# A change to a kernel

A Trainium2 kernel in raw Bass. Each change is traced through the code before it is run; then its result is given, and at the end why.

## The inputs

From the reference program:

~~~python
D_MODEL = 1024
BATCH = 1
SEQ = 1024
DEPTH = 2
N_MIXERS = 2
HEAD_DIM_A = 64
DIL_GROUPS = ((128, 1), (512, 4), (2048, 16))
HEADS_PER_GROUP_A = 6
N_HEADS_A = HEADS_PER_GROUP_A * len(DIL_GROUPS)
WIDTH_A = N_HEADS_A * HEAD_DIM_A
N_BUCKETS = 32
T5_MAX_DISTANCE = 1024
N_HEADS_B = 16
QK_NOPE_DIM = 64
QK_ROPE_DIM = 32
V_HEAD_DIM = 64
Q_LORA_RANK = 256
KV_LORA_RANK = 128
WIDTH_B = N_HEADS_B * V_HEAD_DIM
IN_B = Q_LORA_RANK + KV_LORA_RANK + QK_ROPE_DIM + WIDTH_B
ROPE_THETA = 10000.0
Q_BLOCK = 128
DEPTH_A = (DEPTH + N_MIXERS - 1) // N_MIXERS
DEPTH_B = DEPTH // N_MIXERS
DEEPNORM_ALPHA = (2.0 * DEPTH) ** 0.25
DEEPNORM_BETA = (8.0 * DEPTH) ** -0.25
LN_EPS = 1e-5
RMS_EPS = 1e-6
NEG_INF = -1e30
DA_HEADS = 4
DA_QK_DIM = 64
DA_V_DIM = 2 * DA_QK_DIM
DA_ROT_DIM = DA_QK_DIM // 4
ROPE_THETA_2 = 500000.0
RET_HEADS = 4
RET_QK_DIM = 32
RET_V_DIM = 2 * RET_QK_DIM
RET_THETA = 10000.0
RET_CHUNK = 128
POOL_GROUPS = 4
POOL_DIM = 64
IN_WIDTH = 2560
D_FF = 2816
def setup_inputs(seed=0):
    out = dict(first_inputs(seed))
    for name, value in second_inputs(seed + 1).items():
        if name != "x":
            out[name + "_2"] = value
    return out
def setup_inputs(seed=0):
    import zlib
    import numpy as np
    out = dict(_drawn_inputs(seed))
    spreads = {}
    factors = {'rel_bias': 8.0, 'ada_b': 8.0, 'b_q_norm': 8.0, 'b_w_uq': 7.866, 'b_kv_norm': 8.0}
    for name, (base, spread) in spreads.items():
        noise = np.random.default_rng([zlib.crc32(name.encode()), seed]).standard_normal(out[name].shape)
        drawn = base * np.exp(spread * noise) if base else spread * noise
        out[name] = __import__('jax').numpy.asarray(drawn.astype(out[name].dtype))
    for name, factor in factors.items():
        out[name] = (out[name] * factor).astype(out[name].dtype)
    return out
~~~

## The kernel

This version passes the check below. Parts that the changes do not touch are left out, as marked.

~~~python
import math
from contextlib import ExitStack
import numpy as np
import concourse.bass as bass
from concourse import mybir
F32 = mybir.dt.float32
F32R = mybir.dt.float32r
BF16 = mybir.dt.bfloat16
ALU = mybir.AluOpType
ACT = mybir.ActivationFunctionType
AXX = mybir.AxisListType.X
ALPHA = 4.0 ** 0.25
NS = 11
MASKED = -8e30
def host_constants():
# ... lines 16 to 40 left out
    by8 = np.arange(1024).reshape(128, 8).T.reshape(1024)
    c["k_rope8"] = np.ascontiguousarray(np.stack([natural(co[by8]), natural(si[by8])], 2))
    tab = np.ones((128, 1024), f)
    tab[64:80], tab[80:96] = co.T, co.T
    tab[96:112], tab[112:128] = -si.T, si.T
# ... lines 46 to 74 left out
        self.program, self.of = None, {}
    def up(self, name, key=None, by=1):
        assert self.of.setdefault(name, self.program) == self.program, (name, self.of[name], self.program)
        self.n[name] = self.n.get(name, 0) + by
        self.value[name, key] = self.n[name]
        return self.sems.get(name), by
    def also(self, name, key):
        self.value[name, key] = self.n[name]
    def at(self, name, key=None):
        return (name, self.value[name, key]) if self.emitting else (name, self.value.get((name, key), 0))
# ... lines 85 to 87 left out
    def then_inc(self, sem, by):
        return self
# ... lines 90 to 92 left out
    def wait_ge(self, name, value):
        if self.passed.get(name, 0) < value:
            self.passed[name] = value
            if self.e is not None:
                self.e.wait_ge(self.sig.sems[name], value)
# ... lines 98 to 101 left out
    def activation(self, *a, **k):
        return self.none if self.e is None else self.e.activation(*a, **k)
    def tensor_copy(self, *a):
        return self.none if self.e is None else self.e.tensor_copy(*a)
    def tensor_tensor(self, *a):
        return self.none if self.e is None else self.e.tensor_tensor(*a)
# ... lines 108 to 124 left out
        return self.none if self.e is None else self.e.memset(*a)
    def dma_start(self, *a):
        return self.none if self.e is None else self.e.dma_start(*a)
class Banks:
# ... lines 129 to 135 stand in the diff
        self.begin()
    def begin(self):
        self.next, self.holds, self.before = {}, {}, {}
    def take(self, key, ring):
        r = self.RINGS[ring]
        n = self.next.get(ring, 0)
        self.next[ring] = n + 1
        b = r[n % len(r)]
        self.before[key] = [self.holds[x] for x in b if x in self.holds]
        for x in b:
            self.holds[x] = key
        self.bank[key] = b[0]
        return b[0]
    def freed(self, key):
        return [self.sig.at(self.owner.get(k, "evac_a"), k) for k in self.before[key]]
    def of(self, key):
        return self.bank[key]
# ... lines 153 to 192 left out
class Kernel:
    def __init__(self, nc, I, out):
        self.nc, self.I, self.out = nc, I, out
        self.S = Signals()
        self.B = Banks(self.S)
# ... lines 198 to 202 left out
    def layout(self):
# ... lines 204 to 213 left out
        self.whi = self.place("whi", [128, NS, 512], F32R, off)
        off += NS * 2048
        self.wlo = self.place("wlo", [128, NS, 512], F32R, off)
        self.wst = self.place("wst", [128, NS, 512], F32, off)
        off += NS * 2048
# ... lines 219 to 236 left out
        self.gate = [m.new("g0", [128, 1024]), None]
        self.msh, self.msc = m.new("sh", [128, 1024]), m.new("sc", [128, 1024])
        self.gate[1] = m.new("g1", [128, 1024])
# ... lines 240 to 353 left out
        self.ua, self.ub = r.new("ua", [128, 1026]), r.new("ub", [128, 1026])
# ... lines 355 to 357 left out
        self.m5 = self.tfi[:, 3, half(1)]
        self.m1, self.u2, self.u3 = self.tfi[:, 8, 512:1024], self.tfl[:, 8, 0:512], self.tfl[:, 8, 512:1024]
# ... lines 360 to 376 left out
            self.ps = ctx.enter_context(self.nc.psum_tensor("ps", [128, 8, 512], F32))
# ... lines 378 to 411 left out
        self.S.program = program
# ... lines 413 to 490 left out
    def slot(self, key):
        return self.W[key] % NS
    def split(self, pool, key):
        s, w = self.slot(key), self.wide[key]
        pool.wait_ge(*self.S.at(f"w{s}", key))
        pool.tensor_copy(self.whi[:, s, 0:w], self.wst[:, s, 0:w]).then_inc(*self.S.up("w_hi", key))
        pool.wait_ge(*self.S.at("w_hi", key))
        pool.tensor_tensor(self.wlo[:, s, 0:w], self.wst[:, s, 0:w], self.whi[:, s, 0:w],
                           ALU.subtract).then_inc(*self.S.up("w_lo", key))
    def pe_tiles(self, pe, st, nk, items, nb, ring, terms, wkey, ready, kready=None, after=None, amid=None):
        S, B = self.S, self.B
        sizes = nb if isinstance(nb, tuple) else (nb,) * -(-len(items) // nb)
        for g, size in enumerate(sizes):
            q = sum(sizes[:g])
            group = items[q:q + size]
            end = q + size >= len(items)
            for it in group:
                B.take((st, it), ring if isinstance(ring, str) else ring[g])
            for k in range(nk):
                key = wkey(k)
                if amid is not None:
                    amid(g, k)
                for it in group:
                    b = B.of((st, it))
                    out, three = terms(it, k, self.slot(key), b)
                    pe.wait_ge(*S.at("w_lo", key))
                    if kready is not None:
                        pe.wait_ge(*kready(k, it))
                    if k == 0:
                        for event in B.freed((st, it)):
                            pe.wait_ge(*event)
                        for event in ready(it):
                            pe.wait_ge(*event)
                    for n, (x, y) in enumerate(three):
                        ins = pe.matmul(out, x, y, start=(k == 0 and n == 0), stop=(k == nk - 1 and n == 2))
                    if k == nk - 1:
                        ins.then_inc(*S.up("tile", (st, it)))
                        if end and it == group[-1]:
                            S.also("tile", ("w", key))
                    elif end and it == group[-1]:
                        ins.then_inc(*S.up("tile", ("w", key)))
            if after is not None:
                after(g)
# ... lines 534 to 555 left out
    def act_hi(self, act, key, kt, n, j, after=()):
# ... lines 557 to 560 left out
        act.activation(self.thi[:, kt:kt + n, blk(j)], src, ACT.Copy).then_inc(*self.S.up("hi", key))
# ... lines 562 to 569 left out
        S, B, ps = self.S, self.B, self.ps
# ... lines 571 to 601 left out
    def act_start(self, q):
        S, I = self.S, self.I
# ... lines 604 to 616 left out
        for h in range(2):
            for which in range(2):
                key = ("row", h, which)
                q.wait_ge(*S.at("tile", key))
                q.activation(self.mrow[0:1, half(2 * h + which)], self.ps[0:1, self.B.of(key), :],
                             ACT.Copy).then_inc(*self.B.free(key, "evac_a"))
            for k in range(4 * h, 4 * h + 4):
                q.wait_ge(*S.at("x_mod", k))
                q.activation(self.thi[:, k, :], self.xT[:, k, :], ACT.Copy).then_inc(*S.up("hi", ("x", k)))
        q.dma_start(self.gate[0][:], I["ada_b"][0, 2048:3072].partition_broadcast(128)).then_inc(*S.up("ld_ada", 0, 16))
    def dve_start(self, q):
        S, B, ps = self.S, self.B, self.ps
# ... lines 629 to 642 left out
        for h in range(2):
            for which in range(2):
# ... lines 645 to 647 left out
                q.stt(o, ps[:, B.of(col), 0:4], float(which), o, ALU.add, ALU.add).then_inc(*B.free(col, "evac_v"))
            q.wait_ge(*B.done(col))
            for k in range(4 * h, 4 * h + 4):
                x = self.xT[:, k, :]
                q.tensor_scalar(x, x, self.mc[:, 8 + k:9 + k], self.mc[:, k:k + 1], ALU.mult,
                                ALU.add).then_inc(*S.up("x_mod", k))
# ... lines 654 to 663 left out
        S, B = self.S, self.B
        key = ("ada", layer, which, h)
# ... lines 666 to 676 left out
    def dve_ada(self, q, layer, which, h):
        S, B = self.S, self.B
        key = ("ada", layer, which, h)
# ... lines 680 to 682 left out
        q.stt(o, self.ps[:, B.of(key), :], 1.0 if which == 1 else 0.0, o, ALU.add, ALU.add).then_inc(*B.free(key, "evac_v"))
# ... lines 684 to 709 left out
        S, I = self.S, self.I
# ... lines 711 to 730 left out
        S, B = self.S, self.B
# ... lines 732 to 739 left out
    def dve_second(self, q, n):
        S, B = self.S, self.B
# ... lines 742 to 744 left out
        q.stt(row, self.ps[0:1, B.of(("ar", n)), :], 1.0 if n // 2 == 1 else 0.0, row, ALU.add, ALU.add).then_inc(
            *B.free(("ar", n), "evac_v"))
    def pool_dilated(self, q):
        S = self.S
# ... lines 749 to 758 left out
    def pe_dilated(self, q, g):
        S, B, ps = self.S, self.B, self.ps
        ready = lambda it: [S.at("lo", ("x", 7))]
# ... lines 762 to 863 left out
        S = self.S
# ... lines 865 to 875 left out
        S = self.S
# ... lines 877 to 904 left out
    def act_dilated(self, q, g):
        S, B, ps = self.S, self.B, self.ps
# ... lines 907 to 911 left out
        for it in items_T(3, 4):
            key = (("aq", g), it)
            q.wait_ge(*S.at("tile", key))
            q.activation(*self.scatter_T(self.aq, g, *it, B.of(key)), ACT.Copy).then_inc(*B.free(key, "evac_a"))
        for k in range(8) if g else ():
# ... lines 917 to 919 left out
            q.activation(*self.sorted_plane(self.thi, g, k), ACT.Copy).then_inc(*S.up("perm_hi", (g, k)))
# ... lines 921 to 970 left out
    def act_values(self, q, g, t):
        key = (("av", g), t)
# ... lines 973 to 975 left out
        q.activation(self.av[:, t % 5, :], self.ps[:, self.B.of(key), 0:384], ACT.Copy).then_inc(*self.B.free(key, "evac_a"))
    def copy_pt(self, q, g, u):
        S, B, ps = self.S, self.B, self.ps
        key = ("at", g, u)
# ... lines 980 to 993 left out
    def dve_dilated(self, q, g):
        S, B, ps = self.S, self.B, self.ps
        if g == 0:
# ... lines 997 to 999 left out
            for n in range(3):
                q.wait_ge(*S.at("tile", ("tb", n)))
                q.stt(self.mk[:, n, :], ps[0:6, B.of(("tb", n)), :], 8.0, self.mk[:, n, :], ALU.mult,
                      ALU.add).then_inc(*B.free(("tb", n), "evac_v"))
# ... lines 1004 to 1015 left out
        for i in range(48 + 4):
            if i < 48:
# ... lines 1018 to 1034 left out
                q.tensor_tensor_reduce(self.sb[i % 3][:, 0:w], ps[:, B.of(key), 0:w], bv, -0.125, 3.0e38, ALU.add, ALU.min,
# ... lines 1036 to 1040 left out
            if i > 0 and i % 6 == 0:
# ... lines 1042 to 1044 left out
                q.tensor_scalar(a, a, 1.0, None, ALU.add).then_inc(*S.up("v_seq"))
# ... lines 1046 to 1049 left out
            if 3 <= i < 51 and (i - 3) % 6 == 5:
# ... lines 1051 to 1055 left out
                if g == 2:
                    if j >= 3:
                        q.wait_ge(*S.at("turned", ("T", "y", j - 3, 2)))
# ... lines 1059 to 1064 left out
    def act_y_load(self, q, j):
        if j:
            q.wait_ge(*self.S.at("turned", ("T", "y", j - 1, 1)))
# ... lines 1068 to 1073 left out
        S = self.S
# ... lines 1075 to 1083 left out
    def act_y_hi(self, q, j, n):
        self.act_hi(q, ("T", "y", j, n), *self.TURNS[n], j)
    def dve_combine(self, q, i):
        S = self.S
        def tt(o, a, b, op, key=None):
# ... lines 1089 to 1105 left out
        if (i - 8) % 6 == 0 and 0 <= j < 8:
# ... lines 1107 to 1110 left out
            tt(m, t[:, 0], t[:, 1], ALU.add)
            tt(m, m, t[:, 2], ALU.add)
# ... lines 1113 to 1123 left out
    def dve_y_lo(self, q, j, n):
        self.dve_lo(q, ("T", "y", j, n), *self.TURNS[n], j)
    def act_last_rows(self, q):
        S = self.S
# ... lines 1128 to 1130 left out
        for n, d in enumerate((self.msh, self.msc, self.gate[1])):
# ... lines 1132 to 1136 left out
    EARLY = {"a": 2, "b": 3, "m": 3, "f": 3}
# ... lines 1138 to 1152 left out
    def following(self, st):
        if st == "a":
            return [("lat", k) for k in range(8)]
# ... lines 1156 to 1162 stand in the diff
            for k in self.out_order(st):
                if st != "b" or 8 * h + k > 10:
                    self.split(q, ("wo", st, h, k))
        for key in self.following(st)[:self.EARLY[self.kind(st)]]:
            self.split(q, key)
        for t in range(8 + self.TAIL[self.kind(st)]):
            for j, n in self.rows_at(st, t):
                self.pool_row(q, st, j, n)
            if st == "b":
                for k in self.BETWEEN.get(t, ()):
                    self.split(q, ("c", 0, 3, k))
    def out_ready(self, st, j):
        if st == "a":
            return [self.B.done(("T", "y", j, 2))]
# ... lines 1177 to 1181 left out
    def pe_out(self, q, st):
# ... lines 1183 to 1198 left out
        for h in range(2):
# ... lines 1200 to 1203 left out
            self.pe_tiles(q, ("out", st, h), nk, list(range(8)), 1 if h else 4, "proj",
# ... lines 1205 to 1209 left out
    def pe_row(self, q, st, j, n, last=False):
        if n == self.TAIL[self.kind(st)] and (st != "b" or j < 3 or last):
            r = self.rows[st]
            h = r["hb"][j % len(r["hb"])]
            for i in range(2):
                self.pe_turn(q, ("T", st, j, i), [h[:, blk(4 * i + k)] for k in range(4)],
                             "tq" if self.kind(st) == "m" and j >= 5 else "tr4",
# ... lines 1217 to 1239 left out
    def act_row(self, q, st, j, n):
        S, r, kind = self.S, self.rows[st], self.kind(st)
        z = r["z"][:, j, :]
        if n == self.TAIL[kind]:
            for i in range(2):
                self.act_hi(q, ("T", st, j, i), 4 * i, 4, j)
            if st != "a" or j < 5:
                self.act_store(q, st, j)
            if kind == "f" and j + 5 < 8:
                q.wait_ge(*S.at("turned", ("T", st, j, 1)))
# ... lines 1250 to 1282 left out
        S = self.S
# ... lines 1284 to 1286 left out
    def act_out(self, q, st):
        S, I, r, kind = self.S, self.I, self.rows[st], self.kind(st)
        if kind == "a":
            q.wait_ge(*S.at("y_scaled", 7))
            q.wait_ge(*S.at("turned", ("T", "y", 7, 2)))
# ... lines 1292 to 1303 left out
        if kind == "m":
            q.dma_start(self.tfi[:, 8, 0:176], I["conv"][st[1]]).then_inc(*S.up("ld_conv", st[1], 16))
        for h in range(2):
            for t in range(8):
                if kind == "m":
                    key = (("out", st, h), t)
                    q.wait_ge(*S.at("tile", key))
                    q.activation(r["z"][:, t, half(h)], self.ps[:, self.B.of(key), :], ACT.Copy).then_inc(
# ... lines 1312 to 1318 left out
    def dve_row(self, q, st, j, n):
        S, r, kind = self.S, self.rows[st], self.kind(st)
# ... lines 1321 to 1327 left out
        if kind in "ab" and n == 0:
            q.wait_ge(*self.B.done((("out", st, 1), j)))
            q.wait_ge(*S.at(xrs, (st, j)))
            q.stt(z, xr, ALPHA, z, ALU.mult, ALU.add).then_inc(*S.up("row_x", (st, j)))
# ... lines 1332 to 1342 left out
        elif kind == "a" and n == 2:
            if j in self.POOL_SCALES:
                q.wait_ge(*S.at("row_m", (st, j)))
            else:
                q.wait_ge(*S.at("row_norm", (st, j)))
                if j >= 3:
                    q.wait_ge(*S.at("turned", ("T", st, j - 3, 1)))
                q.tensor_tensor(h, z, self.msc[:], ALU.mult).then_inc(*S.up("row_mv2", (st, j)))
                q.wait_ge(*S.at("row_mv2", (st, j)))
            q.tensor_tensor(h, h, self.msh[:], ALU.add).then_inc(*S.up("row_h", (st, j)))
        elif (kind == "b" and n == 4) or (kind in "mf" and st != ("f", 1) and n == 2):
# ... lines 1354 to 1357 left out
            if j >= 3 and kind != "f":
                q.wait_ge(*S.at("turned", ("T", st, j - 3, 1)))
            q.stt(h, z, self.stat(j, 19), r["gpre"][:], ALU.mult, ALU.mult).then_inc(*S.up("row_h", (st, j)))
        elif kind in "mf" and n == 1:
# ... lines 1362 to 1368 left out
            q.tensor_tensor(z, z, xr, ALU.add).then_inc(*S.up("row_z", (st, j)))
            q.wait_ge(*S.at("row_z", (st, j)))
    def dve_out(self, q, st):
        S, r, kind = self.S, self.rows[st], self.kind(st)
# ... lines 1373 to 1393 left out
    def pool_row(self, q, st, j, n):
        S, r, kind = self.S, self.rows[st], self.kind(st)
        z, h = r["z"][:, j, :], r["hb"][j % len(r["hb"])]
        if kind == "a" and n == 2 and j in self.POOL_SCALES:
            q.wait_ge(*S.at("row_norm", (st, j)))
            q.wait_ge(*S.at("mod_a"))
            if j >= 3:
                q.wait_ge(*S.at("turned", ("T", st, j - 3, 1)))
            q.tensor_tensor(h, z, self.msc[:], ALU.mult).then_inc(*S.up("row_m", (st, j)))
        elif (kind == "a" and n == 3) or (kind == "b" and n == 2):
# ... lines 1404 to 1409 left out
            q.tensor_tensor(z, z, r["g2"][:], ALU.add).then_inc(*S.up("row_zp", (st, j)))
    def tails(self, fn, q, st, rows=None):
# ... lines 1412 to 1427 left out
    def pe_latent(self, q):
        S = self.S
# ... lines 1430 to 1432 left out
        ready = lambda j: [self.T_ready("a", j)]
# ... lines 1434 to 1447 left out
    def act_latent(self, q):
        S, B, I, ps = self.S, self.B, self.I, self.ps
        def evac(j):
            q.wait_ge(*S.at("tile", ("lat", j)))
            q.activation(self.lat[:, j, 0:416], ps[:, B.of(("lat", j)), 0:416], ACT.Copy).then_inc(*B.free(("lat", j), "evac_a"))
# ... lines 1453 to 1461 left out
        def out(j):
# ... lines 1463 to 1471 left out
            q.activation(self.ckh[:, 0, blk(j)], ps[:, b, 256:384], ACT.Copy).then_inc(*S.up("hi", ("lt", j)))
# ... lines 1473 to 1507 left out
        S, B, ps = self.S, self.B, self.ps
# ... lines 1509 to 1545 left out
        S = self.S
# ... lines 1547 to 1569 left out
        S = self.S
# ... lines 1571 to 1616 left out
        S, B = self.S, self.B
        w = ("head", h)
        s = self.slot(w)
        key = ("piece", h, what, hf)
# ... lines 1621 to 1649 left out
    def act_piece(self, q, h, what, hf):
        S, B = self.S, self.B
        key, x, r = ("piece", h, what, hf), h % 2, half(hf)
        p = self.ps[:, B.of(key), :]
        if what == "q":
# ... lines 1655 to 1657 left out
            q.activation(self.qh[x][:, r], self.qs[:], ACT.Copy).then_inc(*S.up("hi", key))
        elif what == "k":
# ... lines 1660 to 1662 left out
            q.activation(self.kh[x][0:64, r], p[0:64, :], ACT.Copy).then_inc(*S.up("hi", key))
# ... lines 1664 to 1672 left out
        S, B = self.S, self.B
        key, x, r = ("piece", h, what, hf), h % 2, half(hf)
# ... lines 1675 to 1696 left out
        key, x, r = ("piece", h, "q", hf), h % 2, half(hf)
# ... lines 1698 to 1701 left out
        S, B, ps = self.S, self.B, self.ps
# ... lines 1703 to 1748 left out
    def act_heads(self, q):
        S, B, ps = self.S, self.B, self.ps
# ... lines 1751 to 1754 left out
        for i in range(128 + 4):
            if i % 2 == 1:
                self.act_head_exp(q, i - 1)
            if i >= 5 and i % 2 == 1:
# ... lines 1759 to 1763 left out
                q.activation(o, ps[r:r + 64, B.of(("bo", p)), :], ACT.Copy).then_inc(*S.up("b_half", p))
            if 3 <= i < 131:
# ... lines 1766 to 1768 left out
                for n in range(2):
                    key = ("bt", u, n)
                    q.wait_ge(*S.at("turned", key))
                    q.activation(self.pth[n][:, :, u % 2 * 128:u % 2 * 128 + 128],
                                 ps[:, B.of(key), :].rearrange("p (a b) -> p a b", a=4), ACT.Copy).then_inc(*S.up("hi", key))
# ... lines 1774 to 1778 left out
        for kt, hf in self.Y_ORDER:
            q.wait_ge(*S.at("b_y", 4 * (2 * kt + 1) + 3))
            q.wait_ge(*S.at("qk", ("b", 127)) if kt < 4 else S.at("turned", ("bt", 127, 1)) if kt < 7 else S.at("pv", ("b", 59)))
            q.activation(self.thi[:, kt, half(hf)], self.tfl[:, kt, half(hf)], ACT.Copy).then_inc(*S.up("hi", ("by", kt, hf)))
    def act_head_exp(self, q, u):
        S, B = self.S, self.B
# ... lines 1785 to 1795 left out
    def dve_heads(self, q):
        S, B, ps = self.S, self.B, self.ps
        for p in self.first_pieces():
            self.dve_piece(q, *p)
        for i in range(128 + 4):
            if i >= 5 and i % 2 == 1:
# ... lines 1802 to 1804 left out
                q.tensor_tensor(o[:, 0:256], ps[r, B.of(("bo", p)), 0:256], o[:, 0:256], ALU.add).then_inc(
# ... lines 1806 to 1829 left out
        for kt, hf in self.Y_ORDER:
# ... lines 1831 to 1833 left out
    def sp_mix(self, sp, l):
        S, win, prev = self.S, self.I["w_in_2"][l], self.before_mix(l)
        for i, n in enumerate(self.PARTS):
# ... lines 1837 to 1841 left out
            if i == 1:
                self.rows_stored(sp, l)
                sp.wait_ge(*S.at("turned", ("T", prev, 7, 1)))
# ... lines 1845 to 1861 left out
        S = self.S
# ... lines 1863 to 1871 left out
    def pe_mix(self, q, l):
        S, B = self.S, self.B
        prev = self.before_mix(l)
        ready = lambda j: [self.T_ready(prev, j)]
# ... lines 1876 to 1899 left out
    def act_mix(self, q, l):
        S, B, I, ps = self.S, self.B, self.I, self.ps
        prev = self.before_mix(l)
        def evac(n, j, dst):
            key = (("c", l, n), j)
            q.wait_ge(*S.at("tile", key))
            q.activation(dst, ps[:, B.of(key), 0:dst.shape[-1]], ACT.Copy).then_inc(*B.free(key, "evac_a"))
# ... lines 1907 to 1920 left out
        for n in self.PARTS:
# ... lines 1922 to 1956 left out
            if n == 5:
                for m, hf in items_T(2, 4):
                    key = (("c", l, 5), (m, hf))
                    q.wait_ge(*S.at("tile", key))
                    q.activation(self.pu[:, m, 16 + hf * 512:16 + hf * 512 + 512], ps[:, B.of(key), :], ACT.Copy).then_inc(
# ... lines 1962 to 1964 left out
    def dve_mix(self, q, l):
        S, B = self.S, self.B
# ... lines 1967 to 1985 left out
        q.wait_ge(*S.at("turned", ("T", prev, 7, 1)))
# ... lines 1987 to 2012 left out
        S, B = self.S, self.B
        key = ("lam", l)
# ... lines 2015 to 2021 left out
        S, t = self.S, self.lamt
# ... lines 2023 to 2026 left out
    def dve_lam_sum(self, q, l):
        S, B, t = self.S, self.B, self.lamt
# ... lines 2029 to 2031 left out
        q.tensor_scalar(t[:, 2:3], t[:, 2:3], -(0.8 - 0.6 * math.exp(-0.3 * l)), None, ALU.add).then_inc(*S.up("lam", l))
# ... lines 2033 to 2037 left out
        S, I = self.S, self.I
# ... lines 2039 to 2069 left out
        S, B, ps = self.S, self.B, self.ps
# ... lines 2071 to 2101 left out
        S, B, ps = self.S, self.B, self.ps
# ... lines 2103 to 2126 left out
    def act_diff(self, q, l):
        S, B, ps = self.S, self.B, self.ps
        for i in range(3, 32 + 4):
            if i < 32:
                self.act_exp(q, l, i)
            if i in self.WINDOWS:
# ... lines 2133 to 2136 left out
                q.activation(self.thi[:, 6 + m, half(hf)], ps[:, B.of(key), :], ACT.Copy, scale=self.psc[:, m:m + 1]).then_inc(
# ... lines 2138 to 2144 left out
            if 3 <= i < 35:
# ... lines 2146 to 2152 left out
                q.activation(self.aT[u % 2][:, 0:w], ps[:, B.of(key), 0:w], ACT.Copy).then_inc(*B.free(key, "evac_a"))
            if 4 <= i < 36:
# ... lines 2155 to 2159 left out
                q.activation(self.co[:, j, h, :], ps[:, B.of(key), 0:128], ACT.Copy, scale=self.cstat(u, 6)).then_inc(
# ... lines 2161 to 2172 left out
        S, B, ps = self.S, self.B, self.ps
# ... lines 2174 to 2188 left out
    def act_diff_hi(self, q, l, h):
        for n in range(2):
# ... lines 2191 to 2193 left out
            q.activation(self.thi[:, h, half(n)], self.ps[:, self.B.of(key), :], ACT.Copy, scale=self.sgm).then_inc(
                *self.S.up("hi", key))
    def dve_diff(self, q, l):
        S, B, ps = self.S, self.B, self.ps
        for i in range(32 + 4):
# ... lines 2199 to 2224 left out
            if 1 <= i < 33:
# ... lines 2226 to 2235 left out
                q.stt(a, self.p2[u % 2][:, 0:w], self.cstat(u, 7), a, ALU.mult, ALU.add).then_inc(*S.up("c_mix", (l, u)))
# ... lines 2237 to 2254 left out
        S = self.S
# ... lines 2256 to 2268 left out
    def pe_retention(self, q, l, i, step):
        S, B, ps = self.S, self.B, self.ps
# ... lines 2271 to 2280 left out
        else:
# ... lines 2282 to 2296 left out
            if i < 7:
                key = ("ru", l, i)
                b = B.take(key, "o2")
# ... lines 2300 to 2304 left out
    def act_retention(self, q, l, i, step):
        S, B, ps = self.S, self.B, self.ps
        a = i % 2
        if step == 0:
# ... lines 2309 to 2313 left out
            q.activation(self.rkt[a][:], ps[:, b, 128:256], ACT.Copy)
            for h in range(4):
                r = slice(32 * h, 32 * h + 32)
                ins = q.activation(self.qb[a][r, blk(h)], ps[r, b, 0:128], ACT.Copy)
            ins.then_inc(*S.up("ret_q", (l, i)))
        elif step == 2:
            q.wait_ge(*S.at("tile", ("ru", l, i) if i < 7 else ("ro", l, i)))
            q.activation(self.on[i], ps[:, B.of(("ro", l, i)), 0:256], ACT.Copy).then_inc(*B.free(("ro", l, i), "evac_a"))
    def dve_retention(self, q, l, i, step):
        S, B, ps = self.S, self.B, self.ps
# ... lines 2324 to 2338 left out
        else:
            if i < 7:
# ... lines 2341 to 2348 left out
                q.stt(self.state[1 - a][:], self.state[a][:], self.cd[:, 0:1], self.um[:], ALU.mult, ALU.add).then_inc(
# ... lines 2350 to 2357 left out
            step_done(q.tensor_reduce(mu, o, AXX, ALU.add))
# ... lines 2359 to 2361 left out
            q.tensor_reduce(self.vs[:, i * 4:i * 4 + 4], sq, AXX, ALU.add).then_inc(*S.up("ret_var", (l, i)))
    def pool_ret_scale(self, q, l):
        S = self.S
# ... lines 2365 to 2371 left out
    def pool_windows(self, q, l):
        S = self.S
# ... lines 2374 to 2379 left out
        for m in range(2):
# ... lines 2381 to 2385 left out
            op(q.tensor_tensor(wa[:, 16:1040], u[:, 16:1040], u[:, 15:1039], ALU.add))
            if m == 0:
                q.tensor_tensor(wb[64:128, 16:1040], wa[64:128, 16:1040], wa[64:128, 14:1038], ALU.add)
                op(q.tensor_copy(wb[0:64, 16:1040], wa[0:64, 16:1040]))
            else:
                op(q.tensor_tensor(wb[:, 16:1040], wa[:, 16:1040], wa[:, 14:1038], ALU.add))
                op(q.tensor_tensor(wa[:, 16:1040], wb[:, 16:1040], wb[:, 12:1036], ALU.add))
                q.tensor_tensor(wb[64:128, 16:1040], wa[64:128, 16:1040], wa[64:128, 8:1032], ALU.add)
# ... lines 2394 to 2398 left out
    def pe_window(self, q, l, m, hf):
        S, B = self.S, self.B
        key = ("win", l, m, hf)
        b = B.take(key, "o2")
        for event in B.freed(key):
            q.wait_ge(*event)
        q.wait_ge(*S.at("windows", (l, m)))
        q.wait_ge(*S.at("ld_pw", l))
# ... lines 2407 to 2412 stand in the diff
    LOADED = ["A22", "S3", "A11", "A12"]
    def wslot(self, s):
        if s < NS:
# ... lines 2416 to 2452 stand in the diff
                    for event in self.up_free(l, m, role):
                        sp.wait_ge(*event)
                row = 512 if role in ("A12", "A22") else 0
                col = 128 * m + (2816 if role in ("S3", "A22") else 0)
# ... lines 2457 to 2464 stand in the diff
        self.sp_hidden(sp, l, 20)
        for n in range(4):
            self.sp_features(sp, l, n)
# ... lines 2468 to 2471 left out
        for n in range(7, 44):
            if n == 8:
                self.sp_hidden(sp, l, 21)
# ... lines 2475 to 2480 left out
    def sp_hidden(self, sp, l, m):
        sp.wait_ge(*self.S.at("g_mul", (l, m)))
        sp.dma_start(self.d_h[l][m], self.tb[:]).then_inc(*self.S.up("st_h", (l, m), 16))
    def sp_down(self, sp, l, e):
        S = self.S
        k, h = e // 2 % 22, e % 2
        if e < 14:
            m, r = 20 + e // 7, self.PRODUCTS[e % 7][0]
            sp.wait_ge(*S.at("tile", (("u7", l, m), r)))
# ... lines 2490 to 2493 left out
    def sp_features(self, sp, l, n):
        S = self.S
        if n < 8:
            sp.wait_ge(*S.at("tile", (("u7", l, 21), "S2" if n < 4 else "S4")))
# ... lines 2498 to 2502 left out
    def split_slot(self, pool, s, key, hi=True):
        h, lo, raw = self.wslot(s)
        if hi:
            pool.tensor_copy(h, raw).then_inc(*self.S.up("w_hi", key))
            pool.wait_ge(*self.S.at("w_hi", key))
# ... lines 2508 to 2514 stand in the diff
        for name, a in (("T1", 0), ("T4", 4)):
            for j in range(4):
                q.wait_ge(*self.T_ready(("m", l), j))
                q.wait_ge(*S.at(f"st{j}", ("m", l)))
# ... lines 2519 to 2525 stand in the diff
                if role[0] == "A":
                    q.wait_ge(*S.at(f"w{s}", key))
                    q.wait_ge(*S.at("u_sum", (l, m, "S4")))
# ... lines 2529 to 2536 left out
        if l == 0:
            for key in self.following(("f", 0))[:self.EARLY["f"]]:
                self.split(q, key)
    def up_operand(self, name, k):
        if name[0] == "T":
# ... lines 2542 to 2544 left out
    def pe_mlp(self, q, l):
        S, B, ps = self.S, self.B, self.ps
        def ready(it):
            return [self.T_ready(("m", l), 4 * it[1] + 3)]
        def plain(it, k, s, b):
            c, r = slice(256 * (k % 2) + 128 * it[0], 256 * (k % 2) + 128 * it[0] + 128), half(it[1])
            return ps[:, b, :], ((self.whi[:, s, c], self.thi[:, k, r]), (self.whi[:, s, c], self.tlo[:, k, r]),
                                 (self.wlo[:, s, c], self.thi[:, k, r]))
        for hf in range(2):
            for m in range(2):
# ... lines 2555 to 2579 stand in the diff
                (xh, xl), w = self.up_operand(x, k), blk(k)
                for n, (a, c) in enumerate(((hi[:, w], xh), (hi[:, w], xl), (lo[:, w], xh))):
                    ins = q.matmul(self.ps[:, bank, :], a, c, start=(b not in begun and k == 0 and n == 0),
                                   stop=(k == 3 and n == 2), skip_group_check=True)
            ins.then_inc(*S.up("tile", (("u7", l, m), role)))
            begun.add(b)
    STAGED = 18
    def pe_down(self, q, l):
        S, B, ps = self.S, self.B, self.ps
        for p in range(2):
            group = range(4 * p, 4 * p + 4)
            for j in group:
                for h in range(2):
                    B.take((("fin", l), j, h), "dn")
# ... lines 2594 to 2636 left out
    def act_mlp(self, q, l):
        S, B, I, ps = self.S, self.B, self.I, self.ps
        st = ("f", l)
        def first(m, hf):
            for s, (u, t) in enumerate(((self.ua, self.ta), (self.ub, self.tb))):
                key = (("up", l, m), (s, hf))
                tile = 22 * s + m
                q.wait_ge(*S.at("tile", key))
                if m:
                    q.wait_ge(*S.at("conv", (l, m - 1, s)))
                    q.wait_ge(*S.at("st_h" if s else "g_mul", (l, m - 1)))
                q.wait_ge(*S.at("u_zero", l))
                q.wait_ge(*S.at("ld_conv", l))
                q.activation(u[:, 2 + hf * 512:514 + hf * 512], ps[:, B.of(key), :], ACT.Copy)
                q.activation(t[:, half(hf)], ps[:, B.of(key), :], ACT.Identity, scale=self.cw[:, 2, tile:tile + 1],
                             bias=self.cbi[:, tile:tile + 1]).then_inc(*B.free(key, "evac_a"))
            if hf:
                S.also("evac_a", ("tap", l, m, 0))
                S.also("evac_a", ("tap", l, m, 1))
        self.tails(self.act_row, q, ("m", l))
        first(0, 0)
        for j in range(8):
            q.wait_ge(*S.at(f"st{j}", ("m", l)))
        first(0, 1)
# ... lines 2661 to 2681 stand in the diff
            else:
                for n in range(4):
                    self.act_feature(q, l, n)
            q.wait_ge(*S.at("tile", (("u7", l, m), "A12")))
            q.wait_ge(*S.at("conv", (l, m - 1, 0)))
            q.activation(self.ua[:, 2:514], ps[:, B.of(key), :], ACT.Copy).then_inc(*B.free(key, "evac_a"))
            self.act_tap(q, l, m, 0)
        self.act_tap(q, l, 21, 1)
        self.act_gelu(q, l, 21)
# ... lines 2691 to 2704 left out
    def act_sums_hi(self, q, l, m):
        S, slots = self.S, self.up_slots(l, m)
        q.wait_ge(*S.at("u_sum", (l, m, "S4")))
        for role in ("S2", "S3", "S1", "S4"):
            h, _, raw = self.wslot(slots[role])
            q.activation(h, raw, ACT.Copy).then_inc(*S.up("s_hi", ("u7", l, m, role)))
    def act_tap(self, q, l, m, s):
        S, tile = self.S, 22 * s + m
        u, t = (self.ub, self.tb) if s else (self.ua, self.ta)
        if s:
            q.wait_ge(*S.at("u_mid", (l, m, "C22")))
            q.wait_ge(*self.B.done(("u7", l, m, 3)))
            q.wait_ge(*S.at("st_h", (l, m - 1)))
        else:
            q.wait_ge(*self.B.done(("u7", l, m, 0)))
            q.wait_ge(*self.B.done(("u7", l, m, 2)))
# ... lines 2721 to 2723 left out
    def act_gelu(self, q, l, m):
        q.wait_ge(*self.S.at("conv", (l, m, 0)))
        q.activation(self.ta[:], self.ta[:], ACT.Gelu_apprx_tanh).then_inc(*self.S.up("g_act", (l, m)))
    def act_feature(self, q, l, n):
        h, _, raw = self.hid[n % 8]
        q.wait_ge(*self.S.at(f"ld_h{n % 8}", (l, n)))
        q.activation(h, raw, ACT.Copy).then_inc(*self.S.up("h_hi", (l, n)))
# ... lines 2731 to 2734 left out
    def dve_mlp(self, q, l):
        S, B, ps = self.S, self.B, self.ps
        st = ("f", l)
        z = self.rows[st]["z"]
        q.memset(self.ua[:, 0:2], 0.0)
        q.memset(self.ub[:, 0:2], 0.0).then_inc(*S.up("u_zero", l))
        self.tails(self.dve_row, q, ("m", l))
        q.wait_ge(*self.T_ready(("m", l), 7))
        def raw(name, dst, a, b, op):
            q.tensor_tensor(dst, a, b, op).then_inc(*S.up("t_raw", (l, name)))
            q.wait_ge(*S.at("t_raw", (l, name)))
        b12, b22 = self.tx["T3"][:], self.tx["T2"][:]
        raw("B12", b12, self.thi[:, 0:4, half(1)].bitcast(F32), self.tlo[:, 0:4, half(1)].bitcast(F32), ALU.add)
        raw("B22", b22, self.thi[:, 4:8, half(1)].bitcast(F32), self.tlo[:, 4:8, half(1)].bitcast(F32), ALU.add)
        q.wait_ge(*S.at("t_early", (l, "T4")))
        raw("T1", self.tw["T1"][:], b12, self.tw["T1"][:], ALU.subtract)
# ... lines 2751 to 2757 stand in the diff
                *S.up("t_lo", (l, name)))
        for name in ("T2", "T3", "T1"):
            low(name)
# ... lines 2761 to 2767 stand in the diff
            q.wait_ge(*S.at("ld_conv", l))
            q.stt(t[:], u[:, 1:1025], self.cw[:, 1, tile:tile + 1], t[:], ALU.mult, ALU.add).then_inc(*S.up("v_seq"))
            q.wait_ge(*S.last("v_seq"))
            q.stt(t[:], u[:, 0:1024], self.cw[:, 0, tile:tile + 1], t[:], ALU.mult, ALU.add).then_inc(*S.up("conv", (l, m, s)))
        def gate(m):
            q.wait_ge(*S.at("g_act", (l, m)))
            q.wait_ge(*S.at("conv", (l, m, 1)))
            q.tensor_tensor(self.tb[:], self.tb[:], self.ta[:], ALU.mult).then_inc(*S.up("g_mul", (l, m)))
        def u2(m):
# ... lines 2777 to 2798 stand in the diff
            q.wait_ge(*S.at("tile", (("u7", l, m), "S4")))
            q.wait_ge(*S.at("conv", (l, m - 1, 0)))
            q.tensor_tensor(self.ua[:, 514:1026], ps[:, B.of(key), :], self.u2, ALU.add).then_inc(*B.free(key, "evac_v"))
        def c21(m):
            key = ("u7", l, m, 3)
            q.wait_ge(*S.at("tile", (("u7", l, m), "A22")))
            q.tensor_tensor(self.ub[:, 2:514], ps[:, B.of(key), :], self.u2, ALU.add).then_inc(*B.free(key, "evac_v"))
# ... lines 2806 to 2821 stand in the diff
            u2(m)
            gate(m - 1)
            u3(m)
            if m + 1 < self.FF:
                self.dve_up_sums(q, l, m + 1, 0)
            c22(m)
            if m + 1 < self.FF:
                self.dve_up_sums(q, l, m + 1, 1)
            if m + 1 == self.FF:
                for n in range(4):
                    self.dve_feature(q, l, n)
            c12(m)
        c21(21)
        conv(21, 0)
        conv(21, 1)
        gate(21)
# ... lines 2838 to 2853 left out
    def dve_up_sums(self, q, l, m, part=None):
        S, slots = self.S, self.up_slots(l, m)
        w = {r: self.wslot(slots[r])[2] for r in slots}
        def loaded(*roles):
            for r in roles:
                q.wait_ge(*S.at(f"w{slots[r]}", ("u7", l, m, r)))
        def put(name, a, b, op):
            if name != "S3":
                for event in self.up_free(l, m, name):
                    q.wait_ge(*event)
            q.tensor_tensor(w[name], w[a], w[b], op).then_inc(*S.up("u_sum", (l, m, name)))
        if part != 1:
            loaded("S3", "A22")
            put("S1", "S3", "A22", ALU.add)
            loaded("A11")
            q.wait_ge(*S.at("u_sum", (l, m, "S1")))
            put("S2", "S1", "A11", ALU.subtract)
        if part != 0:
            put("S3", "A11", "S3", ALU.subtract)
            loaded("A12")
            q.wait_ge(*S.at("u_sum", (l, m, "S2")))
            put("S4", "A12", "S2", ALU.subtract)
# ... lines 2876 to 2879 left out
def declare(nc, inputs):
    arrays = {n: np.ascontiguousarray(inputs[n]) for n in _INS}
    conv = np.concatenate([arrays.pop("conv_w_2"), arrays.pop("conv_b_2")[:, None]], 1)
    arrays["conv"] = np.ascontiguousarray(conv.reshape(2, 4, 44, 128).transpose(0, 3, 1, 2).reshape(2, 128, 176))
# ... lines 2884 to 2897 left out
~~~

## The check

Each version is built for the chip and then run in the instruction-level simulator with its race detector on. The run must end, and the outputs must be finite and agree with the reference within bounds. A version can fail by a data race, a semaphore race, a deadlock, NaN or inf, wrong values, a read of memory that it has not written, or a refusal by the build. The simulator fills memory that was never written with NaN and refuses most reads of bytes that still belong to an earlier tile.

## Change 1, to the kernel above

~~~diff
--- before.py
+++ after.py
@@ -129,7 +129,8 @@
     RINGS = {"proj": [(0,), (1,), (2,), (3,)], "tr4": [(4,), (5,), (6,), (7,)], "s2": [(0, 1), (2, 3)],
              "s3": [(0,), (1,)], "t3": [(2,), (3,)], "d3": [(4,), (5,)], "o3": [(6,)], "a3": [(7,)], "t2": [(4,), (5,)], "o2": [(6,), (7,)],
              "all": [(i,) for i in range(8)],
-             "up0": [(i,) for i in (0, 1, 4, 5, 2, 3, 6, 7)], "tq": [(i,) for i in (6, 7, 2, 3, 6, 7)],
+             "up0": [(i,) for i in (0, 1, 4, 5, 2, 3, 6, 7)], "up2": [(0,), (1,), (2,), (3,)],
+             "up7": [(i % 8,) for i in range(4, 12)], "tq": [(i,) for i in (6, 7, 2, 3, 6, 7)],
              "dn": [(i % 8,) for i in range(4, 12)]}
     def __init__(self, sig):
         self.sig, self.owner, self.bank = sig, {}, {}
@@ -1156,7 +1157,7 @@
         if st == "b":
             return [("c", 0, 3, k) for k in range(8)]
         if st[0] == "m":
-            return [("up", st[1], m, k) for m in range(2) for k in range(4)]
+            return [("up", st[1], m, k) for m in range(self.PLAIN) for k in range(4)]
         return [("c", 1, 3, k) for k in range(8)]
     def pool_out(self, q, st):
         for h in range(2):
@@ -2407,6 +2408,7 @@
         q.matmul(self.ps[:, b, :], self.pw[:, m, :], self.wa[:, 16 + hf * 512:528 + hf * 512], start=True, stop=True).then_inc(
             *S.up("tile", key))
     FF = 22
+    PLAIN = 3
     PRODUCTS = [("A11", "B11", 0), ("S2", "T2", 1), ("S3", "T3", 3), ("S1", "T1", 2), ("A12", "B21", 0), ("S4", "B22", 2),
                 ("A22", "T4", 3)]
     HEIR = {"A11": "A22", "S2": "S3", "S3": "A11", "S1": "A12", "A12": "S1", "S4": "S2", "A22": "S4"}
@@ -2416,37 +2418,34 @@
             return self.whi[:, s, :], self.wlo[:, s, :], self.wst[:, s, :]
         return self.thi[:, s - NS, half(1)], self.tlo[:, s - NS, half(1)], self.tfl[:, s - NS, half(1)]
     def up_slots(self, l, m):
-        if m >= 4:
+        if m >= self.PLAIN + 2:
             return {self.HEIR[r]: s for r, s in self.up_slots(l, m - 2).items()}
-        slots = [[self.slot(("up", l, x, k)) for k in range(4)] for x in range(2)]
-        if m == 3:
-            free = slots[1] + [NS, NS + 1, NS + 2]
-        else:
-            free = [s for s in range(NS) if s not in slots[0] + slots[1]] + slots[0]
+        slots = [[self.slot(("up", l, x, k)) for k in range(4)] for x in range(3)]
+        free = slots[2] + [NS, NS + 1, NS + 2] if m > self.PLAIN else slots[0][1:] + slots[1]
         return dict(zip(self.LOADED + ["S1", "S2", "S4"], free))
     def up_free(self, l, m, role):
-        if m >= 4:
+        if m >= self.PLAIN + 2:
             (old,) = [r for r, x in self.HEIR.items() if x == role]
             return [self.S.at("tile", (("u7", l, m - 2), old))]
-        if m == 3:
-            return [self.S.at("tile", (("up", l, 1), (1, 1))), self.S.at("t_raw", (l, "B12"))]
-        return [self.S.at("tile", (("up", l, 0), (1, 1)))]
+        if m > self.PLAIN:
+            return [self.S.at("tile", (("up", l, 2), (1, 1))), self.S.at("t_raw", (l, "B12"))]
+        return [self.S.at("tile", (("up", l, 1), (1, 1)))]
     def down_slots(self, l):
         return [self.up_slots(l, m)[r] for m in (20, 21) for r, _, _ in self.PRODUCTS]
     def sp_mlp(self, sp, l):
         S, wu = self.S, self.I["w_up_2"][l]
-        for m in range(2):
+        for m in range(self.PLAIN):
             for kk in range(4):
                 pieces = []
                 for i in range(2):
                     r = blk(2 * kk + i)
                     pieces += [(256 * i, wu[r, blk(m)]), (256 * i + 128, wu[r, 2816 + 128 * m:2944 + 128 * m])]
                 self.load(sp, ("up", l, m, kk), pieces)
-        for m in range(2, self.FF):
+        for m in range(self.PLAIN, self.FF):
             slots = self.up_slots(l, m)
             for role in self.LOADED:
                 s = slots[role]
-                if m == 2:
+                if m == self.PLAIN:
                     for event in self.freeing.get(s, []):
                         sp.wait_ge(*event())
                 else:
@@ -2457,8 +2456,8 @@
                 sp.dma_start(self.wslot(s)[2].rearrange("p (k n) -> p k n", k=4),
                              wu[row:row + 512, col:col + 128].rearrange("(k p) n -> p k n", p=128)).then_inc(
                     *S.up(f"w{s}", ("u7", l, m, role), 16))
-            if m >= 3:
-                self.sp_hidden(sp, l, m - 3)
+            for n in (0, 1) if m == self.PLAIN else (m - 3,) if m > self.PLAIN + 1 else ():
+                self.sp_hidden(sp, l, n)
         self.sp_hidden(sp, l, 19)
         for e in range(7):
             self.sp_down(sp, l, e)
@@ -2508,7 +2507,7 @@
         pool.tensor_tensor(lo, raw, h.bitcast(F32), ALU.subtract).then_inc(*self.S.up("w_lo", key))
     def pool_mlp(self, q, l):
         S = self.S
-        for key in self.following(("m", l))[self.EARLY["m"]:]:
+        for key in self.following(("m", l))[self.EARLY["m"]:8]:
             self.split(q, key)
         self.tails(self.pool_row, q, ("m", l))
         q.wait_ge(*S.at("row_h", (("m", l), 7)))
@@ -2519,7 +2518,9 @@
             q.tensor_tensor(self.tw[name][:], self.thi[:, a:a + 4, half(0)].bitcast(F32),
                             self.tlo[:, a:a + 4, half(0)].bitcast(F32), ALU.add).then_inc(
                 *S.up("t_early", (l, name)))
-        for m in range(2, self.FF):
+        for key in self.following(("m", l))[8:]:
+            self.split(q, key)
+        for m in range(self.PLAIN, self.FF):
             slots = self.up_slots(l, m)
             for role, _, _ in self.PRODUCTS:
                 key, s = ("u7", l, m, role), slots[role]
@@ -2555,25 +2556,27 @@
                 self.pe_tiles(q, ("up", l, m), 8, [(0, hf), (1, hf)], 2, "up0", plain, lambda k: ("up", l, m, k // 2), ready)
             if hf == 0:
                 self.tails(self.pe_row, q, ("m", l))
-        for m in range(2, self.FF):
+        for hf in range(2):
+            self.pe_tiles(q, ("up", l, 2), 8, [(0, hf), (1, hf)], 2, "up2", plain, lambda k: ("up", l, 2, k // 2), ready)
+        for m in range(self.PLAIN, self.FF):
             self.pe_block(q, l, m)
         self.pe_down(q, l)
     def pe_block(self, q, l, m):
         S, B = self.S, self.B
         slots = self.up_slots(l, m)
         for b in range(4):
-            B.take(("u7", l, m, b), "all")
+            B.take(("u7", l, m, b), "up7")
         begun = set()
         for role, x, b in self.PRODUCTS:
             key, bank = ("u7", l, m, b), B.of(("u7", l, m, b))
             q.wait_ge(*S.at("w_lo", ("u7", l, m, role)))
-            if m == 2 and x[0] == "T":
+            if m == self.PLAIN and x[0] == "T":
                 q.wait_ge(*S.at("t_lo", (l, x)))
             if b not in begun:
                 for event in B.freed(key):
                     q.wait_ge(*event)
             else:
-                q.wait_ge(*(S.at("m1", (l, m)), None, S.at("u_mid", (l, m, "C22")) if m > 2 else S.at("m5", l),
+                q.wait_ge(*(S.at("m1", (l, m)), None, S.at("u_mid", (l, m, "C22")) if m > self.PLAIN else S.at("m5", l),
                             S.at("u_mid", (l, m, "U3")))[b])
             hi, lo, _ = self.wslot(slots[role])
             for k in range(4):
@@ -2661,21 +2664,24 @@
         for name in ("T3", "T2", "T1", "T4"):
             q.wait_ge(*S.at("t_raw", (l, name)))
             q.activation(self.th[name][:], self.tw[name][:], ACT.Copy).then_inc(*S.up("t_hi", (l, name)))
-        self.act_sums_hi(q, l, 2)
+        self.act_sums_hi(q, l, self.PLAIN)
         self.act_gelu(q, l, 0)
-        for m in range(2, self.FF):
-            if m > 2:
+        first(1, 0)
+        first(1, 1)
+        self.act_gelu(q, l, 1)
+        for m in range(self.PLAIN, self.FF):
+            if m > self.PLAIN:
                 self.act_tap(q, l, m - 1, 1)
             key = ("u7", l, m, 0)
             q.wait_ge(*S.at("tile", (("u7", l, m), "A11")))
-            if m > 2:
+            if m > self.PLAIN:
                 q.wait_ge(*B.done(("u7", l, m - 1, 1)))
             q.activation(self.m1, ps[:, B.of(key), :], ACT.Copy).then_inc(*S.up("m1", (l, m)))
-            if m == 2:
-                q.wait_ge(*S.at("tile", (("u7", l, 2), "S1")))
-                q.activation(self.m5, ps[:, B.of(("u7", l, 2, 2)), :], ACT.Copy).then_inc(*S.up("m5", l))
-                first(1, 0)
-                first(1, 1)
+            if m == self.PLAIN:
+                q.wait_ge(*S.at("tile", (("u7", l, m), "S1")))
+                q.activation(self.m5, ps[:, B.of(("u7", l, m, 2)), :], ACT.Copy).then_inc(*S.up("m5", l))
+                first(2, 0)
+                first(2, 1)
             self.act_gelu(q, l, m - 1)
             if m + 1 < self.FF:
                 self.act_sums_hi(q, l, m + 1)
@@ -2751,7 +2757,7 @@
         raw("T3", self.tw["T3"][:], b22, b12, ALU.subtract)
         raw("T2", self.tw["T2"][:], b22, self.tw["T1"][:], ALU.subtract)
         raw("T4", self.tw["T4"][:], self.tw["T4"][:], self.tw["T2"][:], ALU.subtract)
-        self.dve_up_sums(q, l, 2)
+        self.dve_up_sums(q, l, self.PLAIN)
         def low(name):
             q.wait_ge(*S.at("t_hi", (l, name)))
             q.tensor_tensor(self.tl[name][:], self.tw[name][:], self.th[name][:].bitcast(F32), ALU.subtract).then_inc(
@@ -2761,7 +2767,7 @@
         def conv(m, s):
             u, t = (self.ub, self.tb) if s else (self.ua, self.ta)
             tile = 22 * s + m
-            if m < 2:
+            if m < self.PLAIN:
                 q.wait_ge(*S.at("evac_a", ("tap", l, m, s)))
             else:
                 q.wait_ge(*S.at("tap", (l, m, s)))
@@ -2777,22 +2783,22 @@
             key = ("u7", l, m, 1)
             q.wait_ge(*S.at("tile", (("u7", l, m), "S2")))
             q.wait_ge(*S.at("m1", (l, m)))
-            if m > 2:
+            if m > self.PLAIN:
                 q.wait_ge(*B.done(("u7", l, m - 1, 3)))
             q.tensor_tensor(self.u2, ps[:, B.of(key), :], self.m1, ALU.add).then_inc(*B.free(key, "evac_v"))
         def u3(m):
             q.wait_ge(*S.at("tile", (("u7", l, m), "S3")))
             q.wait_ge(*B.done(("u7", l, m, 1)))
-            if m > 2:
+            if m > self.PLAIN:
                 q.wait_ge(*S.at("u_mid", (l, m - 1, "C22")))
             q.tensor_tensor(self.u3, ps[:, B.of(("u7", l, m, 3)), :], self.u2, ALU.add).then_inc(*S.up("u_mid", (l, m, "U3")))
         def c22(m):
             q.wait_ge(*S.at("tile", (("u7", l, m), "S1")))
             q.wait_ge(*S.at("u_mid", (l, m, "U3")))
             q.wait_ge(*S.at("conv", (l, m - 1, 1)))
-            if m == 2:
+            if m == self.PLAIN:
                 q.wait_ge(*S.at("m5", l))
-            q.tensor_tensor(self.ub[:, 514:1026], ps[:, B.of(("u7", l, m, 2)), :] if m > 2 else self.m5, self.u3, ALU.add).then_inc(
+            q.tensor_tensor(self.ub[:, 514:1026], ps[:, B.of(("u7", l, m, 2)), :] if m > self.PLAIN else self.m5, self.u3, ALU.add).then_inc(
                 *S.up("u_mid", (l, m, "C22")))
         def c12(m):
             key = ("u7", l, m, 2)
@@ -2806,16 +2812,20 @@
         conv(0, 0)
         conv(0, 1)
         gate(0)
-        u2(2)
-        u3(2)
         low("T4")
-        self.dve_up_sums(q, l, 3)
         conv(1, 0)
         conv(1, 1)
-        c22(2)
         gate(1)
-        c12(2)
-        for m in range(3, self.FF):
+        p = self.PLAIN
+        u2(p)
+        u3(p)
+        self.dve_up_sums(q, l, p + 1)
+        conv(2, 0)
+        conv(2, 1)
+        c22(p)
+        gate(2)
+        c12(p)
+        for m in range(p + 1, self.FF):
             c21(m - 1)
             conv(m - 1, 0)
             conv(m - 1, 1)
~~~

### Trace

1. The diff, in order.
- Rings: adds "up2" (banks 0,1,2,3) and "up7" (banks 4,5,6,7,0,1,2,3).
- `following`: 12 plain up keys instead of 8. `PLAIN = 3` is new.
- `up_slots`/`up_free`: the first Strassen-like block is 3, block 4 uses the plain-2 slots plus `NS..NS+2`, later blocks inherit from m-2.
- `sp_mlp`: a third plain tile is loaded; hidden stores 0 and 1 come after block 3's loads, and m-3 is stored from m=5.
- `pool_mlp`: splits for ("up", l, 2, k) move after the T1/T4 sums.
- `pe_mlp`/`pe_block`: plain tile 2 goes on "up2", blocks 3..21 on "up7" instead of "all".
- `act_mlp`: `first(1, ·)` and gelu 1 precede the loop; `first(2, ·)` sits inside it at m=3.
- `dve_mlp`: convolutions, gates and block steps are reordered, and special cases move from 2 to 3.

2. Weight slots. Let w be the load index of ("up", l, 0, 0). The twelve loads occupy w..w+11 modulo 11, so ("up", l, 2, 3) reuses the slot of ("up", l, 0, 0). Block 3 takes `slots[0][1:] + slots[1]`, that is w+1..w+7, seven slots for seven roles. Block 4 takes `slots[2]`, that is w+8, w+9, w+10 and w+11 (= w), plus 11, 12 and 13. The two sets are disjoint and cover all 14. Could the sums of block 3 overwrite tile 1 weights still in use? S1, S2 and S4 lie in w+5..w+7, and `put` waits for `("tile", (("up", l, 1), (1, 1)))`, the last item of the last plain-1 group. Matmuls complete in program order by the Trainium skill's page on TensorE, so that wait covers every earlier read.

3. Block 4's extra slots alias `thi`/`tlo[:, 0:3, half(1)]`, which plain 2 with hf=1 still reads. `up_free` for m=4 returns the tile of ("up", l, 2), (1, 1), together with `t_raw` B12, and SP waits on both before loading. That closes it. `m5` aliases `tfi[:, 3, half(1)]`; it is written after block 3's S1 tile, which follows plain 2 on PE.

4. Loads and splits. The fourth plain-2 load needs the slot of ("up", l, 0, 0), last used by the hf=1 group of m=0. That group needs no plain-2 weight. The pool splits plain 2 after the T1/T4 sums, which wait on row transposes and `st{j}` of rows 0 to 3; PE runs those transposes in `pe_out`, before the hf=0 groups of tiles 0 and 1, whose splits come earlier than the sums. No cycle here. The body of `load` and the filling of `freeing` are left out.

5. Hidden stores. `first(1, 0)` with s=1 waits on `st_h` (l, 0). SP issues that after block 3's four loads, which need only plain 0 and 1 released, and after `g_mul` 0. DVE reaches gate 0 after `dve_up_sums(q, l, 3)` and `low` of T2, T3, T1. ACT converts T3, T2, T1, T4 and does `act_sums_hi` 3 and gelu 0 first. Then `conv(1, ·)` waits for `first(1, ·)`, gate 1 waits for gelu 1, and SP stores hidden 1. `first(2, 0)` then has its `st_h` (l, 1). At m=4 SP stores nothing, at m=5 it stores 2, and at m=21 it stores 18; the following line stores 19. Every index appears once.

6. Banks in layer 0. "up0" gives tile 0/hf 0 banks 0,1, tile 1/hf 0 banks 4,5, tile 0/hf 1 banks 2,3, tile 1/hf 1 banks 6,7. "up2" then gives tile 2 banks 0,1 and 2,3, freed by `first(0, 0)` and `first(0, 1)`. Block 3 is the first user of "up7": counter 0, banks 4,5,6,7. Their holders are plain tile 1, evacuated by `first(1, 0)` and `first(1, 1)`, now ahead of the loop. Block 3 can start. Block 4 has banks 0..3, freed by `first(2, ·)`, which ACT reaches after block 3's A11 and S1 tiles. Layer 0 goes through.

7. Does the same hold in layer 1? `take` advances `self.next[ring]` and uses `r[n % len(r)]`. Blocks 3..21 are 19 blocks, each with four takes: 76. 76 mod 8 is 4. The "up7" counter therefore enters layer 1 at position 4, and block 3 of layer 1 gets banks 0,1,2,3. "up0" advanced by 8 and "up2" by 4, both whole turns, so plain tile 2 again has banks 0,1,2,3. Before the change there were 20 blocks, 80 takes, a whole number of turns, so this loop alone caused no shift.

8. Following it on PE: for (("u7", 1, 3, 0)) `before` holds (("up", 1, 2), (0, 0)), the latest holder of bank 0. Before A11's first matmul PE runs `for event in B.freed(key): q.wait_ge(*event)`, a wait for that tile's `evac_a`. The only evacuation is the second activation of `first(2, 0)` with s=0.

9. On ACT in layer 1, after `first(1, 1)` and gelu 1, the loop enters m=3. Its first wait is `q.wait_ge(*S.at("tile", (("u7", l, m), "A11")))`; only afterwards, and after the S1 tile, comes `first(2, 0)`. PE waits for ACT's evacuation of plain tile 2, and ACT waits for PE's A11 tile of block 3. Could the semaphore value be reached by another increment? `evac_a` rises only through ACT's own program, and ACT is stopped before that count. `tile` is PE's, likewise stopped. The cycle is closed.

10. Could the counter be reset between layers? `begin` clears `next`, `holds` and `before` together. The printed call is in the constructor, and other callers are left out. A reset per layer would also drop the holders on which `freed` between stages depends. Nothing printed resets it inside the PE program, and both layers run through `pe_mlp(q, l)`. A residual doubt stays, since the driver is not shown.

11. Remaining places. `dn` takes 16 per layer, two whole turns. The HEIR map applied from 4 to 20 is a permutation of seven roles, so `down_slots` still lists 14 distinct slots; release waits inside the omitted part of `sp_down` cannot be checked. DVE's block 4 order (c21(3), conv 3, u2(4), gate 3) matches ACT's `act_tap(3, 1)` at its m=4 trip. The new activations read PSUM and write SBUF, legal for ScalarE, and no buffer grows.

12. Weighing: slots, stores and operand reuse close on printed waits. The bank rotation does not: 19 blocks leave "up7" half a turn off, and in layer 1 block 3 wants banks whose evacuation ACT performs only after that block has begun. It occurs on every schedule. The forecast is a deadlock in the second MLP, with the omitted callers of `begin` as the main uncertainty.

Verdict before the run: it deadlocks (chance of passing: 13 in 100).

### Result

The version deadlocked.

~~~text
DeadlockException: Deadlock detected!
simulate(): machine quiescent with 43 timeline(s) still parked — deadlock:
  core 0 I-1680: parked on SemWait { wait: SyncWait { sync_type: semaphore, id: 132, ant_name: Some("tile"), wait_mode: sem_ge_imm, wait_value: Some(1050), wait_reg: None }, receive_overhead_ns: 0 }
  core 0 I-20290: parked on SemWait { wait: SyncWait { sync_type: semaphore, id: 146, ant_name: Some("evac_a"), wait_mode: sem_ge_imm, wait_value: Some(481), wait_reg: None }, receive_overhead_ns: 29 }
  core 0 I-28093: parked on SemWait { wait: SyncWait { sync_type: semaphore, id: 132, ant_name: Some("tile"), wait_mode: sem_ge_imm, wait_value: Some(1050), wait_reg: None }, receive_overhead_ns: 8 }
~~~

## Trying a fix

Steps 7 to 9 found it. Likely I-20290 is PE waiting for `evac_a` 481, I-28093 is ACT waiting for `tile` 1050, and I-1680 is SP waiting to reuse that A11 slot; 40 parked timelines are unshown. Banks must follow block parity, not a counter left half-turned.

~~~diff
--- before.py
+++ after.py
@@ -131,5 +131,5 @@
              "all": [(i,) for i in range(8)],
              "up0": [(i,) for i in (0, 1, 4, 5, 2, 3, 6, 7)], "up2": [(0,), (1,), (2,), (3,)],
-             "up7": [(i % 8,) for i in range(4, 12)], "tq": [(i,) for i in (6, 7, 2, 3, 6, 7)],
+             "up7": [(i,) for i in range(4, 8)], "tq": [(i,) for i in (6, 7, 2, 3, 6, 7)],
              "dn": [(i % 8,) for i in range(4, 12)]}
     def __init__(self, sig):
@@ -2566,5 +2566,5 @@
         slots = self.up_slots(l, m)
         for b in range(4):
-            B.take(("u7", l, m, b), "up7")
+            B.take(("u7", l, m, b), "up7" if m % 2 else "up2")
         begun = set()
         for role, x, b in self.PRODUCTS:
~~~

Odd blocks take banks 4 to 7 and even ones 0 to 3 in both layers. Per layer "up7" has 10 × 4 = 40 takes and "up2" has 4 + 9 × 4 = 40, whole turns of four. Layer 0 keeps its banks, and block 21 still ends on 4 to 7 before "dn". No memory grows. A race or slot fault that the deadlock hid in layer 1 remains possible, but its order now matches layer 0, so passing is likely. Chance of passing: 86 in 100.

The patched version passed the check.

The pass confirms that the half-turn into layer 1 caused the stop; the version was not run on a chip. The patch cures the fault and gives up only the single eight-bank ring. "Banks must follow block parity" is too strong: calling `first(2, 0)` and `first(2, 1)` ahead of ACT's loop would break this cycle too, with the counter left as it was (not run). The engine readings stay inferences.

## Why change 1 failed

A rotation carried between layers must complete whole turns per layer, or the next layer's first banks must be freed before the evacuating engine waits for the new block. The rule comes from the code: the wait cycle has no other incrementer. Before the change, block 2 took banks that `first(0, 0)` and `first(0, 1)` freed ahead of the loop.

A chip would hang too: the Trainium skill's page on debugging hangs lists unsatisfiable semaphore waits as a cause.

The trace in hindsight. The forecast was right. Step 7 decided it, and steps 8 and 9 closed the cycle; all recount correctly.

Step 3 is false in naming the writer of the extra slots, "SP waits on both before loading". Slots `NS` to `NS + 2` go to S1, S2 and S4, which DVE's `put` writes after waiting for the same `up_free` events; SP's four loads for block 4 go to `slots[2]`.

Step 10 rested on the left-out callers of `begin`. The patched version leaves layer 0's banks as they were, so its pass, with the deadlock before it, settles that the counter was not reset between layers. Step 11 is too wide in "The new activations read PSUM": the added `act_gelu(q, l, 1)` reads and writes `self.ta`, which is not PSUM; the copies in `first` do read PSUM. Steps 4 and 11 leave `load`, `freeing` and `sp_down` unseen. The run showed no second fault.

To carry over. When a change alters how often a loop takes from a rotating bank ring that persists across layers, compute takes per layer modulo the ring length. If the remainder is not zero, check that the next layer's first banks are freed before the evacuating engine waits for the new block's tiles.
